# A change to a kernel

A Trainium2 kernel in Tile. Each change is traced through the code before it is run; then its result is given, and at the end why.

## The inputs

From the reference program:

~~~python
D_MODEL = 1024
BATCH = 1
SEQ = 512
DEPTH = 2
N_ATTN_HEADS = 8
HEAD_DIM = D_MODEL // 16
ATTN_DIM = N_ATTN_HEADS * HEAD_DIM
Q_BLOCK = 128
FORGET_BIAS_MEAN = 3.0
POOL_WINDOWS = (2, 4, 8, 16)
N_POOL_GROUPS = len(POOL_WINDOWS)
POOL_GROUP_DIM = D_MODEL // 8
POOL_DIM = N_POOL_GROUPS * POOL_GROUP_DIM
EVEN_IN_DIM = 3 * ATTN_DIM + N_ATTN_HEADS + POOL_DIM
EVEN_MIX_DIM = ATTN_DIM + POOL_DIM
CONV_DIM = D_MODEL
CONV_WIDTH = 31
D_FF = 2816
FFN_CONV_WIDTH = 3
EPS = 1e-6
N_EVEN = (DEPTH + 1) // 2
N_ODD = DEPTH // 2
kernel_name = "fox_pool_conformer_convffn_hybrid"
_drawn_inputs = setup_inputs
def setup_inputs(seed: int = 0) -> dict:
    key = jax.random.key(seed)
    ks = jax.random.split(key, 24)
    nrm = lambda k, shape, s: jax.random.normal(k, shape, jnp.float32) * s
    d = D_MODEL
    return {
        "x": nrm(ks[0], (BATCH, SEQ, d), 1.0),
        "even_norm_g": 1.0 + nrm(ks[1], (N_EVEN, d), 0.05),
        "even_w_in": nrm(ks[2], (N_EVEN, d, EVEN_IN_DIM), d ** -0.5),
        "even_b_f": FORGET_BIAS_MEAN + nrm(ks[3], (N_EVEN, N_ATTN_HEADS), 0.5),
        "even_q_norm_g": 1.0 + nrm(ks[4], (N_EVEN, HEAD_DIM), 0.05),
        "even_k_norm_g": 1.0 + nrm(ks[5], (N_EVEN, HEAD_DIM), 0.05),
        "even_w_pool": nrm(ks[6], (N_EVEN, N_POOL_GROUPS, POOL_GROUP_DIM, POOL_GROUP_DIM), POOL_GROUP_DIM ** -0.5),
        "even_pool_scale": 1.0 + nrm(ks[7], (N_EVEN, POOL_DIM), 0.1),
        "even_w_out": nrm(ks[8], (N_EVEN, EVEN_MIX_DIM, d), EVEN_MIX_DIM ** -0.5),
        "odd_norm_g": 1.0 + nrm(ks[9], (N_ODD, d), 0.05),
        "odd_w_pw1": nrm(ks[10], (N_ODD, d, 2 * CONV_DIM), d ** -0.5),
        "odd_dw_w": nrm(ks[11], (N_ODD, CONV_WIDTH, CONV_DIM), CONV_WIDTH ** -0.5),
        "odd_dw_b": nrm(ks[12], (N_ODD, CONV_DIM), 0.02),
        "odd_ln_g": 1.0 + nrm(ks[13], (N_ODD, CONV_DIM), 0.05),
        "odd_ln_b": nrm(ks[14], (N_ODD, CONV_DIM), 0.02),
        "odd_w_pw2": nrm(ks[15], (N_ODD, CONV_DIM, d), CONV_DIM ** -0.5),
        "ffn_norm_g": 1.0 + nrm(ks[16], (DEPTH, d), 0.05),
        "ffn_w_up": nrm(ks[17], (DEPTH, d, 2 * D_FF), d ** -0.5),
        "ffn_conv_w": nrm(ks[18], (DEPTH, FFN_CONV_WIDTH, 2 * D_FF), FFN_CONV_WIDTH ** -0.5),
        "ffn_conv_b": nrm(ks[19], (DEPTH, 2 * D_FF), 0.02),
        "ffn_w_down": nrm(ks[20], (DEPTH, D_FF, d), D_FF ** -0.5),
    }
def setup_inputs(seed=0):
    import zlib
    import numpy as np
    out = dict(_drawn_inputs(seed))
    spreads = {}
    factors = {'even_q_norm_g': 6.48,
     'even_k_norm_g': 5.615,
     'odd_dw_b': 3.219,
     'odd_ln_b': 6.405,
     'ffn_conv_b': 3.261}
    for name, (base, spread) in spreads.items():
        noise = np.random.default_rng([zlib.crc32(name.encode()), seed]).standard_normal(out[name].shape)
        drawn = base * np.exp(spread * noise) if base else spread * noise
        out[name] = __import__('jax').numpy.asarray(drawn.astype(out[name].dtype))
    for name, factor in factors.items():
        out[name] = (out[name] * factor).astype(out[name].dtype)
    return out
~~~

## The kernel

This version passes the check below. Parts that the changes do not touch are left out, as marked.

~~~python
import itertools
import math
from contextlib import ExitStack
import concourse.bass as bass
import concourse.tile as tile
from concourse import mybir
from concourse._compat import with_exitstack
from concourse.masks import make_identity
F32 = mybir.dt.float32
F32R = mybir.dt.float32r
AF = mybir.ActivationFunctionType
ALU = mybir.AluOpType
AX = mybir.AxisListType
P = 128
T = 512
D = 1024
KT = D // P
H = 8
HD = 64
TC = T // 32
NPAIR = H // 2
QB = T // P
DFF = 2816
FT = DFF // P
CW = 31
ENGINES = {"pe": mybir.EngineType.PE, "v": mybir.EngineType.DVE, "s": mybir.EngineType.Activation,
           "g": mybir.EngineType.Pool, "sp": mybir.EngineType.SP}
WINDOWS = (2, 4, 8, 16)
PAD = 16
EPS = 1e-6
MASKED = -1e30
_COLS = (
# ... lines 33 to 40 left out
NCOL = _n
FIRST = COL["odd_g"]
class Plan:
    def __init__(self, free, slots):
        self.free, self.tasks = dict(free), []
        self.slots = {k: [min(free.values())] * n for k, n in slots.items()}
    def add(self, engine, cost, key, fn, *after, lag=0.0, take=(), give=()):
        self.tasks.append((engine, cost, key, fn, after, lag, take, give))
        return len(self.tasks) - 1
# ... lines 50 to 81 left out
def hybrid_trunk(ctx: ExitStack, tc: tile.TileContext, x, prm, w_qk, w_v, w_f, w_u, w_pool,
                 w_out, w_pw1, w_dw, w_pw2, w_up, w_down, out):
    nc = tc.nc
    V, S, G, PE = nc.vector, nc.scalar, nc.gpsimd, nc.tensor
    cst = ctx.enter_context(tc.tile_pool(name="cst", bufs=1))
    per = ctx.enter_context(tc.tile_pool(name="per", bufs=1))
    wp = ctx.enter_context(tc.tile_pool(name="wp", bufs=3))
    ps = ctx.enter_context(tc.tile_pool(name="ps", bufs=1, space=bass.MemoryType.PSUM))
    BANKS = {"ps": 3, "s": 4, "o": 1}
    def bank(tag="ps"):
        return ps.tile([P, T], F32, tag=tag, name="bank", bufs=BANKS[tag])
    turn = itertools.cycle(["ps", "s", "ps", "s", "ps", "s", "s", "o"])
    pt = cst.tile([P, NCOL], F32, name="pt")
    res = {"x": per.tile([P, KT, T], F32, tag="x", name="xr")}
    def col(name, i=0, n=1):
        c = COL[name] + i
        return pt[:, c:c + n]
    ones_m = cst.tile([P, P], F32, name="ones_m")
    V.memset(ones_m, 1.0 / D)
    eps = cst.tile([P, 1], F32, name="eps")
    V.memset(eps, EPS)
    warm = cst.tile([P, 1], F32, name="warm")
    S.activation(out=warm, in_=eps, func=AF.Copy)
    ident = cst.tile([P, P], F32, name="ident")
    make_identity(nc, ident)
    def load_raw(src, shape):
        raw = wp.tile([P, *shape], F32, tag="wr", name="raw", bufs=3)
        nc.sync.dma_start(out=raw, in_=src)
        return raw
    def w_high(raw, shape):
        wh = wp.tile([P, *shape], F32R, tag="wh", name="wh", bufs=3)
        S.activation(out=wh, in_=raw, func=AF.Copy)
        return wh
    def w_low(raw, wh, shape, on=V):
        wl = wp.tile([P, *shape], F32R, tag="wl", name="wl", bufs=3)
        on.tensor_tensor(out=wl, in0=raw, in1=wh.bitcast(F32), op=ALU.subtract)
        return wl
    def load_parts(raw, shape, on=V):
        wh = w_high(raw, shape)
        return wh, w_low(raw, wh, shape, on)
    def load(src, shape, on=V):
        return load_parts(load_raw(src, shape), shape, on)
    def products(acc, terms, first=True, last=True):
        n = len(terms)
        for i, (ah, al, bh, bl) in enumerate(terms):
            PE.matmul(acc, lhsT=ah, rhs=bh, start=(first and i == 0), stop=False)
            PE.matmul(acc, lhsT=ah, rhs=bl, start=False, stop=False)
            PE.matmul(acc, lhsT=al, rhs=bh, start=False, stop=(last and i == n - 1))
    def split(src, h, l, g=None):
        if g is None:
            S.activation(out=h, in_=src, func=AF.Copy)
            V.tensor_tensor(out=l, in0=src, in1=h.bitcast(F32), op=ALU.subtract)
        else:
            S.activation(out=h, in_=src, func=AF.Identity, scale=g)
            V.scalar_tensor_tensor(out=l, in0=src, scalar=g, in1=h.bitcast(F32),
                                   op0=ALU.mult, op1=ALU.subtract)
    def fold(src, pool):
        t = pool.tile([P, TC, 32], F32, tag="tt", name="fold")
        V.transpose(out=t.rearrange("p a b -> p (a b)"), in_=src)
        return t[:, :, 0:1]
    def unfold(dst, src):
        V.transpose(out=dst.rearrange("p (a b) -> p a b", b=32), in_=src.to_broadcast([P, TC, 32]))
    def inv_sqrt(src, pool, n=TC):
        r = pool.tile([P, 2 * TC, 1], F32, tag="r16", name="r16", bufs=2)[:, 0:n]
        S.activation(out=r, in_=src, func=AF.Sqrt, bias=eps)
        V.reciprocal(out=r, in_=r)
        return r
    class Normed:
        def __init__(self, gname, goff, tmp):
            self.g, self.goff, self.tmp = gname, goff, tmp
            self.h = per.tile([P, KT, T], F32R, tag="xh", name="xh")
            self.l = per.tile([P, KT, T], F32R, tag="xl", name="xl")
            self.s = per.tile([P, T], F32, tag="ssum", name="ssum")
            self.r = per.tile([P, T], F32, tag="rstd", name="rstd")
        def add(self, k):
            split(res["x"][:, k], self.h[:, k], self.l[:, k], col(self.g, self.goff + k))
            if k == 0:
                S.activation(out=self.s, in_=res["x"][:, k], func=AF.Square)
            else:
                sq = self.tmp.tile([P, T], F32, tag="tt", name="sq")
                S.activation(out=sq, in_=res["x"][:, k], func=AF.Square)
                V.tensor_tensor(out=self.s, in0=self.s, in1=sq, op=ALU.add)
        def finish(self):
            ms = bank("o")
            PE.matmul(ms, lhsT=ones_m, rhs=self.s, start=True, stop=True)
            m16 = fold(ms, self.tmp)
            r16 = inv_sqrt(m16, self.tmp)
            unfold(self.r, r16)
            return m16, r16
    def residual(acc, n, nxt):
        xn = res["x"][:, n]
        V.tensor_tensor(out=xn, in0=acc, in1=xn, op=ALU.add)
        if nxt is None:
            nc.sync.dma_start(out=out[:, n], in_=xn)
        else:
            nxt.add(n)
    own = [slice(0, HD), slice(HD, P)]
    def even_layer(next_norm):
        with tc.tile_pool(name="att", bufs=1) as at, tc.tile_pool(name="att2", bufs=2) as a2, \
                tc.tile_pool(name="att4", bufs=4) as a4:
            idle = bank("o")
            for _ in range(11):
                PE.matmul(idle[:, 0:P], lhsT=ones_m, rhs=ones_m, start=True, stop=True)
            nc.sync.dma_start(out=pt[:, :FIRST], in_=prm[:, :FIRST])
            first_w = (w_f, w_qk[4], w_qk[0])
            raws = [wp.tile([P, KT, P], F32, tag="wr", name="raw", bufs=3) for _ in first_w]
            parts = [(wp.tile([P, KT, P], F32R, tag="wh", name="wh", bufs=3),
                      wp.tile([P, KT, P], F32R, tag="wl", name="wl", bufs=3)) for _ in first_w]
            K2 = KT // 2
            nrm = Normed("even_g", 0, a4)
            accs0 = [bank() for _ in first_w]
            nc.sync.dma_start(out=res["x"][:, 0], in_=x[:, 0])
            for k0 in (0, K2):
                half = slice(k0, k0 + K2)
                for raw, w in zip(raws, first_w):
                    nc.sync.dma_start(out=raw[:, half], in_=w[:, half])
                for k in range(k0 + 1, min(k0 + K2 + 1, KT)):
                    nc.sync.dma_start(out=res["x"][:, k], in_=x[:, k])
            nc.sync.dma_start(out=pt[:, FIRST:], in_=prm[:, FIRST:])
            for k in range(KT):
                nrm.add(k)
                if k % K2 == 0:
                    half = slice(k, k + K2)
                    for raw, (wh, wl) in zip(raws, parts):
                        S.activation(out=wh[:, half], in_=raw[:, half], func=AF.Copy)
                        V.tensor_tensor(out=wl[:, half], in0=raw[:, half],
                                        in1=wh[:, half].bitcast(F32), op=ALU.subtract)
                for acc, (wh, wl) in zip(accs0, parts):
                    products(acc, [(wh[:, k], wl[:, k], nrm.h[:, k], nrm.l[:, k])],
                             first=(k == 0), last=(k == KT - 1))
            def steps(acc, wh, wl):
                for k in range(KT):
                    products(acc, [(wh[:, k], wl[:, k], nrm.h[:, k], nrm.l[:, k])],
                             first=(k == 0), last=(k == KT - 1))
                    yield
            def project(wh, wl):
                acc = bank()
                for _ in steps(acc, wh, wl):
                    pass
                return acc
            m16, r16 = nrm.finish()
            eps_x = at.tile([P, TC, 1], F32, name="eps_x")
            V.tensor_scalar(out=eps_x, in0=m16, scalar1=EPS, scalar2=EPS * EPS - EPS,
                            op0=ALU.mult, op1=ALU.add)
            rtok = at.tile([P, QB, 1], F32, name="rtok")
# ... lines 227 to 230 left out
            at.tile([P, 40], F32, name="gap0")
            ones_h = at.tile([P, P], F32, name="ones_h")
# ... lines 233 to 235 left out
            qg8 = at.tile([P, 1], F32, name="qg8")
            V.tensor_scalar(out=qg8, in0=col("q_g"), scalar1=1.0 / math.sqrt(HD), scalar2=None,
                            op0=ALU.mult)
            at.tile([P, 56], F32, name="gap1")
            ident_r = at.tile([P, P], F32R, name="ident_r")
            V.tensor_copy(out=ident_r, in_=ident)
            msk = at.tile([P, P], F32, name="msk")
# ... lines 243 to 245 left out
            msk_r = at.tile([P, P], F32R, name="msk_r")
            V.tensor_copy(out=msk_r, in_=msk)
            oth = [own[1], own[0]]
            qB = [at.tile([P, 2, T], F32R, name=f"qB{i}") for i in range(2)]
            f = at.tile([P, T], F32, tag="k0", name="f")
            V.tensor_tensor(out=f, in0=accs0[0], in1=nrm.r, op=ALU.mult)
            e = at.tile([P, T + 64], F32, tag="u", name="e")[:, 0:T]
# ... lines 253 to 258 left out
            c = at.tile([P, T], F32, tag="mx", name="c")
            V.memset(e, 1.0)
            V.tensor_tensor_scan(out=c, data0=e, data1=f, initial=0.0, op0=ALU.mult, op1=ALU.add)
            ch = at.tile([P, T], F32R, tag="mxh", name="ch")
            cl = at.tile([P, T], F32R, tag="mxl", name="cl")
            split(c, ch, cl)
            ch, cl = ch.bitcast(F32), cl.bitcast(F32)
            def rows_of(out, i):
                t = a4.tile([P, T], F32, tag="tt", name="rows")
                V.tensor_scalar(out=t, in0=ch, scalar1=col("rows", 3 * i),
                                scalar2=col("rows", 3 * i + 2), op0=ALU.mult, op1=ALU.add)
                V.scalar_tensor_tensor(out=out, in0=cl, scalar=col("rows", 3 * i + 1), in1=t,
                                       op0=ALU.mult, op1=ALU.add)
            rows_q = a4.tile([P, T], F32, tag="tt", name="rows_q")
# ... lines 273 to 276 left out
            rows_k = at.tile([P, T], F32, tag="k0", name="rows_k")
            rows_of(rows_k, 1)
            vhl = per.tile([P, KT, T], F32R, tag="x", name="vhl")
            vh, vl = vhl[:, 0:QB], vhl[:, QB:]
            def values():
                accs = [bank(t) for t in ("s",) * 4]
                for j in range(KT // 2):
                    wh, wl = load(w_v[:, 2 * j:2 * j + 2], [2, T])
                    for t in range(QB):
                        tk = slice(t * P, (t + 1) * P)
                        products(accs[t], [(nrm.h[:, k, tk], nrm.l[:, k, tk], wh[:, k - 2 * j],
                                            wl[:, k - 2 * j]) for k in (2 * j, 2 * j + 1)],
                                 first=(j == 0), last=(j == KT // 2 - 1))
                for t in range(QB):
                    split(accs[t], vh[:, t], vl[:, t], rtok[:, t])
            mh = at.tile([P, KT, T], F32R, name="mh")
            ml = at.tile([P, KT, T], F32R, name="ml")
            def square(acc):
                sq = a4.tile([P, T], F32, tag="tt", name="sq")
                S.activation(out=sq, in_=acc, func=AF.Square)
                return sq
            def mean_square(sq):
                ms = bank("o")
                PE.matmul(ms, lhsT=ones_h, rhs=sq, start=True, stop=True)
                return fold(ms, a4)
            def qk_finish(pr, acc_k, acc_q, m_k, m_q):
                m = at.tile([P, 4, TC, 1], F32, tag="m", name="m")[:, 0:2]
                V.tensor_tensor(out=m[:, 0], in0=m_k, in1=eps_x, op=ALU.add)
                V.tensor_tensor(out=m[:, 1], in0=m_q, in1=eps_x, op=ALU.add)
                r = inv_sqrt(m.rearrange("p a b o -> p (a b) o"), a4, 2 * TC)
                nrmd = []
                for i, (acc, g) in enumerate(((acc_k, col("k_g")), (acc_q, qg8))):
                    t = a4.tile([P, T], F32, tag="tt", name="fac")
                    unfold(t, r[:, i * TC:(i + 1) * TC])
                    V.scalar_tensor_tensor(out=t, in0=acc, scalar=g, in1=t, op0=ALU.mult,
                                           op1=ALU.mult)
                    nrmd.append(t)
                    yield
                kn, qn = nrmd
                kA = a2.tile([P, 2, T], F32R, tag="kA", name="kA")
                kB = a2.tile([P, 2, T], F32R, tag="kB", name="kB")
                qA = a2.tile([P, 2, T], F32R, tag="qA", name="qA")
                for b in range(2):
                    o, p = own[b], oth[b]
                    S.activation(out=kA[o, b], in_=kn[o], func=AF.Copy)
                    S.activation(out=qA[o, b], in_=qn[o], func=AF.Copy)
                    S.activation(out=qA[p, b], in_=qn[o], func=AF.Copy)
                    V.tensor_tensor(out=kA[p, b], in0=kn[o], in1=kA[o, b].bitcast(F32),
                                    op=ALU.subtract)
                    V.tensor_tensor(out=qB[pr % 2][o, b], in0=qn[o], in1=qA[o, b].bitcast(F32),
                                    op=ALU.subtract)
                    yield
                    G.tensor_copy(out=kB[o, b], in_=kA[o, b].bitcast(F32))
                    V.tensor_scalar(out=kB[p, b], in0=rows_k[p],
                                    scalar1=col("head", 2 * pr + b)[p], scalar2=None,
                                    op0=ALU.mult)
                    yield
                ready[pr] = kA, kB, qA, qB[pr % 2]
            def pool_mix(g, acc):
                w = WINDOWS[g]
                u = at.tile([P, T + 64], F32, tag="u", name="u")[:, 0:PAD + T]
                G.memset(u[:, 0:PAD], 0.0)
                V.tensor_tensor(out=u[:, PAD:], in0=acc, in1=nrm.r, op=ALU.mult)
                yield
                cur, sh = u, 1
                while sh < w:
                    nx = a2.tile([P, PAD + T], F32, tag="us", name="us")
# ... lines 344 to 349 left out
                mx = at.tile([P, T], F32, tag="mx", name="mx")
# ... lines 351 to 357 left out
                xh = at.tile([P, T], F32R, tag="mxh", name="mxh")
                xl = at.tile([P, T], F32R, tag="mxl", name="mxl")
                split(mx, xh, xl)
                wh, wl = load(w_pool[:, g], [P])
                for _ in range(4):
                    yield
                acc = bank()
                products(acc, [(wh, wl, xh, xl)])
                split(acc, mh[:, NPAIR + g], ml[:, NPAIR + g], col("pool_scale", g))
            def out_step(job, k, first, last):
                acc, wh, wl = job
                products(acc, [(wh[:, k], wl[:, k], mh[:, k], ml[:, k])], first, last)
            ready, started, did = {}, [], []
            EARLY = [(n, k) for k in (4, 5, 0, 1, 6, 2) for n in range(2)]
            EARLY += [(2, k) for k in (4, 5, 6, 0, 1, 2, 7)]
            jobs = [("k", 2), ("q", 2), ("u", 0), ("k", 3), ("q", 3), ("u", 1), ("u", 2),
                    ("u", 3)]
            source = {"k": lambda i: w_qk[4 + i], "q": lambda i: w_qk[i], "u": lambda i: w_u[i]}
            def fill():
                def fetch(n):
                    return load(source[jobs[n][0]](jobs[n][1]), [KT, P], G)
                later = [(1, finish1)]
                acc, sq, ms = {}, {}, {}
                w = fetch(0)
                for n, (kind, i) in enumerate(jobs):
                    nxt_w = fetch(n + 1) if n + 1 < len(jobs) else None
                    acc[kind] = bank()
                    for _ in steps(acc[kind], *w):
                        yield
                        later = [(t - 1, f) for t, f in later
                                 if t > 1 or next(f, later) is not later]
                    w = nxt_w
                    if kind == "u":
                        later.append((1, pool_mix(i, acc["u"])))
                        continue
                    sq[kind] = square(acc[kind])
                    def stats(kind=kind, i=i, got=dict(acc), sq=sq[kind]):
                        ms[kind] = mean_square(sq)
                        yield
                        if kind == "q":
                            yield from qk_finish(i, got["k"], got["q"], ms["k"], ms["q"])
                    later.append((3, stats()))
                for n, k in EARLY:
                    if n == 2 and later:
                        for _, f in later:
                            for _ in f:
                                yield
                        later = []
                    if n == len(started):
                        started.append((bank(), *load(w_out[n], [KT, P], G)))
                        did.append([])
                    out_step(started[n], k, not did[n], False)
                    did[n].append(k)
                    yield
                    later = [(t - 1, f) for t, f in later
                             if t > 1 or next(f, later) is not later]
                for _, f in later:
                    for _ in f:
                        yield
            m_k, m_q = mean_square(square(accs0[1])), mean_square(square(accs0[2]))
            for _ in qk_finish(0, accs0[1], accs0[2], m_k, m_q):
                pass
            values()
            accs1 = [project(*load(source[t](1), [KT, P])) for t in "kq"]
            m_k, m_q = mean_square(square(accs1[0])), mean_square(square(accs1[1]))
            finish1 = qk_finish(1, accs1[0], accs1[1], m_k, m_q)
            def logits(pr, b, qb):
                kA, kB, qA, qb_ = ready[pr]
                n = (qb + 1) * P
                tk = slice(qb * P, n)
                s = bank("s")
                sn = s[:, 0:n]
                PE.matmul(sn, lhsT=qA[:, b, tk], rhs=kA[:, b, 0:n], start=True, stop=False)
                PE.matmul(sn, lhsT=qb_[:, b, tk], rhs=kB[:, b, 0:n], start=False, stop=False)
                PE.matmul(s[:, tk], lhsT=ident_r, rhs=msk_r, start=False, stop=True)
                nm = a4.tile([P, 1], F32, tag="nm", name="nm")
                V.tensor_reduce(out=nm, in_=sn, axis=AX.X, op=ALU.max, negate=True)
                p = a4.tile([P, T], F32, tag="p", name="p", bufs=3)
                z = a4.tile([P, 1], F32, tag="z", name="z")
                S.activation(out=p[:, 0:n], in_=sn, func=AF.Exp, bias=nm, accum_out=z)
                V.reciprocal(out=z, in_=z)
                V.tensor_scalar(out=p[:, 0:n], in0=p[:, 0:n], scalar1=z, scalar2=None,
                                op0=ALU.mult)
                return p
            def turned(p, qb, ph, pl):
                pT = bank("s")
                for j in range(qb + 1):
                    PE.transpose(pT[:, j * P:(j + 1) * P], p[:, j * P:(j + 1) * P], ident)
                at_ = slice(qb, 4 * qb + 1, 3)
                with tc.high_priority():
                    split(pT[:, 0:(qb + 1) * P].rearrange("p (j q) -> p j q", q=P), ph[:, at_],
                          pl[:, at_])
            def weighted(pr, b, ph, pl):
                acc = bank("o")
                vc = slice(pr * P, (pr + 1) * P)
                for j in range(QB):
                    blk = slice(4 * j, 3 * j + QB)
                    products(acc[:, j * P:T], [(vh[:, j, vc], vl[:, j, vc], ph[:, blk], pl[:, blk])],
                             first=(j == 0), last=(j == QB - 1))
                split(acc[own[b]], mh[own[b], pr], ml[own[b], pr])
            PACE = 2.3
# ... lines 459 to 461 left out
            with tc.manual_schedule(engines={mybir.EngineType.PE}):
                pend = [logits(*items[0]), logits(*items[1])]
                after = None
                for i, (pr, b, qb) in enumerate(items):
                    if qb == QB - 1:
                        ph = at.tile([P, 13, P], F32R, tag="ph", name="ph")
                        pl = at.tile([P, 13, P], F32R, tag="pl", name="pl")
                    ahead = items[min(i + 2, len(items) - 1)]
                    while done < PACE * (i + 1) or ahead[0] not in ready:
                        done += 1
                        if next(fl, 0) == 0:
                            break
                    if i + 2 < len(items):
                        pend.append(logits(*ahead))
                    if after is not None:
                        weighted(*after)
                        after = None
                    turned(pend.pop(0), qb, ph, pl)
                    if qb == 0:
                        after = pr, b, ph, pl
                weighted(*after)
                for _ in fl:
                    pass
            res["x"] = per.tile([P, KT, T], F32, tag="x", name="xr")
            for k in range(KT):
                nc.sync.dma_start(out=res["x"][:, k], in_=x[:, k])
            nxt = next_norm()
            for n in range(KT):
                job = started[n] if n < len(started) else (bank(next(turn)),
                                                    *load(w_out[n], [KT, P]))
                done_k = did[n] if n < len(did) else []
                order = [k for k in (4, 5, 6, 0, 1, 2, 7, 3) if k not in done_k]
                for k in order:
                    out_step(job, k, not done_k and k == order[0], k == order[-1])
                residual(job[0], n, nxt)
            nxt.finish()
            return nxt
    FOURS = (0, 2, 1, 5, 3, 4, 5, 5)
    ON_G = (14, 11, 10, 9, 8, 5, 3, 2)
    APART = (0, 1, 2, 4, 5, 6, 7)
    ON_PE = 4
    def odd_layer(nrm, next_norm):
        with tc.tile_pool(name="cnv", bufs=1) as cv, tc.tile_pool(name="cnv2", bufs=2) as c2, \
                tc.tile_pool(name="cnv4", bufs=4) as c4, \
                tc.tile_pool(name="cnv6", bufs=6) as c6, \
                tc.tile_pool(name="cnvd", bufs=2, space=bass.MemoryType.DRAM) as dr:
            v = cv.tile([P, KT, T], F32, name="v")
            ones_t = cv.tile([P, P], F32R, name="ones_t")
            w4 = cv.tile([P, KT * 32], F32, name="w4")
            nc.sync.dma_start(out=w4, in_=w_dw)
            eye = cv.tile([P, 2, 32], F32, name="eye")[:, 0:1]
# ... lines 513 to 515 left out
            stack = [cv.tile([P, 4, CW + T], F32, name=f"stack{i}") for i in range(2)]
            for st in stack:
                G.memset(st[:, :, 0:CW], 0.0)
            sv = cv.tile([P, T], F32, name="sv")
            sq = cv.tile([P, T], F32, name="sqs")
            mus = cv.tile([P, T], F32, name="mus")
            rs = cv.tile([P, T], F32, name="rs")
            zh = cv.tile([P, KT, T], F32R, name="zh")
            dg = cv.tile([P, sum(FOURS), 4, 32], F32, tag="zl", name="dg")
# ... lines 525 to 530 left out
                                    in0=eye.to_broadcast([P, n, 32]),
                                    in1=wi.to_broadcast([P, n, 32]), op=ALU.mult)
            V.memset(rs[:, 0:P], -1.0 / P)
            V.tensor_copy(out=ones_t, in_=rs[:, 0:P])
            v0, v0h, v0l = mus, zh[:, KT - 2], zh[:, KT - 1]
            plan = Plan({"pe": 0.0, "v": -4.0, "s": -4.0, "g": -4.0, "sp": -12.0},
                        {"raw": 3, "wh": 3, "wl": 3, "ps": 3, "s": 4, "o": 1, "a": 2, "tt": 2,
                         "u": 4, "d": 2, "stack0": 1, "stack1": 1, "y2": 2, "tap": 6})
            add = plan.add
            r_known = add(None, 0.0, 0.0, None, lag=5.0)
            squares, gemms = {}, []
            def conv(i, pivot, sums):
                mine = {}
                s0, s1 = 4 * FOURS[i], 4 * FOURS[i] + ON_G[i]
                y = v[:, i]
                def wcol(s):
                    return col("dw_w", i * CW + CW - 1 - s)
                def shifted(s):
                    return mine["u"][:, CW - s:CW - s + T]
                def gemm(j):
                    tag = ("ps", "ps", "ps", "o")[(2 * i + j) % 4]
                    def raw():
                        mine["raw", j] = load_raw(w_pw1[2 * i + j], [KT, P])
                    def high():
                        mine["wh", j] = w_high(mine["raw", j], [KT, P])
                    def low():
                        mine["wl", j] = w_low(mine["raw", j], mine["wh", j], [KT, P])
                    def mm():
                        mine["acc", j] = bank(tag)
                        wh, wl = mine["wh", j], mine["wl", j]
                        products(mine["acc", j], [(wh[:, k], wl[:, k], nrm.h[:, k], nrm.l[:, k])
                                                  for k in range(KT)])
                    key = i + 0.4 * j
                    t = add("sp", 1.0, key - 9.0, raw, lag=3.3, take=["raw"])
                    t = add("s", 1.05, key - 9.0, high, t, take=["wh"])
                    t = add("v", 1.25, key - 9.0, low, t, take=["wl"], give=["raw"])
                    gemms.append(add("pe", 5.44, key - 6.2, mm, t, take=[tag], give=["wh", "wl"]))
                    return gemms[-1], tag
                def times_r(j):
                    mine["g", j] = c2.tile([P, T], F32, tag="tt", name="ab") if j else \
                        mine["acc", 0]
                    V.tensor_tensor(out=mine["g", j], in0=mine["acc", j], in1=nrm.r, op=ALU.mult)
                def sigmoid():
                    S.activation(out=mine["g", 1], in_=mine["g", 1], func=AF.Sigmoid)
                def zeros():
                    mine["u"] = c4.tile([P, CW + T], F32, tag="u", name="u")
                    G.memset(mine["u"][:, 0:CW], 0.0)
                def gated():
                    V.tensor_tensor(out=mine["u"][:, CW:], in0=mine["g", 0], in1=mine["g", 1],
                                    op=ALU.mult)
# ... lines 581 to 587 left out
                def spill():
                    mine["d"] = dr.tile([P, 3 + T], F32, tag="d", name="d")
                    nc.sync.dma_start(out=mine["d"], in_=mine["u"][:, CW - 3:])
                def fetch(n):
                    nc.sync.dma_start(out=stack[i % 2][fourth[n], :, CW:],
                                      in_=mine["d"][:, 3 - n:3 - n + T].rearrange(
                                          "(g c) t -> c g t", c=32))
                def mean(n):
                    if n == 0:
                        mine["c"] = bank("s")
                    PE.matmul(mine["c"], lhsT=ones_t, rhs=(v0h, v0l)[n], start=(n == 0), stop=False)
                def four(m):
                    for g in range(4):
                        PE.matmul(mine["c"][fourth[g]], lhsT=dg[:, sum(FOURS[:i]) + m, g],
                                  rhs=stack[i % 2][:, g, CW - 4 * m:CW - 4 * m + T],
                                  start=False, stop=(m == FOURS[i] - 1))
# ... lines 604 to 617 left out
                def begin_g():
                    mine["y2"] = c2.tile([P, T], F32, tag="y2", name="y2")
                    S.activation(out=mine["y2"], in_=shifted(s0), func=AF.Identity,
                                 scale=wcol(s0), bias=col("dw_b", i))
                def tap_s(s):
                    mine[s] = c6.tile([P, T], F32, tag="tap", name="tap")
                    S.activation(out=mine[s], in_=shifted(s), func=AF.Identity, scale=wcol(s))
                def tap_g(s):
                    G.tensor_tensor(out=mine["y2"], in0=mine["y2"], in1=mine[s], op=ALU.add)
# ... lines 627 to 631 left out
                def begin_v(s):
                    mine["e"] = bank("s")
                    S.activation(out=mine["e"], in_=shifted(s), func=AF.Identity, scale=wcol(s))
                def tap_v(s):
                    acc = mine["e" if i in APART else "c"]
                    V.scalar_tensor_tensor(out=acc, in0=shifted(s), scalar=wcol(s), in1=acc,
                                           op0=ALU.mult, op1=ALU.add)
# ... lines 639 to 646 left out
                add(None, 0.0, 0.0, None, *used, give=["u"])
                def total(out, acc, y2):
                    V.tensor_tensor(out=out, in0=mine[acc], in1=y2, op=ALU.add)
                def square():
                    squares[i] = c2.tile([P, T], F32, tag="a", name="sq")
                    S.activation(out=squares[i], in_=y, func=AF.Square)
# ... lines 653 to 671 left out
                def high():
                    S.activation(out=v0h, in_=v0, func=AF.Copy)
                def low():
                    V.tensor_tensor(out=v0l, in0=v0, in1=v0h.bitcast(F32), op=ALU.subtract)
                def first_mean():
                    mine["c"] = bank("s")
                    PE.matmul(mine["c"], lhsT=ones_t, rhs=v0h, start=True, stop=False)
                    PE.matmul(mine["c"], lhsT=ones_t, rhs=v0l, start=False, stop=True)
# ... lines 680 to 692 left out
            ms = {}
            def summed(name, tag, what, first, last):
                if first:
                    ms[name] = bank(tag)
                PE.matmul(ms[name], lhsT=ones_m, rhs=what(), start=first, stop=last)
# ... lines 698 to 714 left out
            zl = cv.tile([P, KT, T], F32R, tag="zl", name="zl")
            def less_mean(k):
                V.tensor_tensor(out=v[:, k], in0=v[:, k], in1=mus, op=ALU.subtract)
            def parts_of(k):
                y, g, b = v[:, k], col("ln_g", k), col("ln_b", k)
                V.tensor_tensor(out=y, in0=y, in1=rs, op=ALU.mult)
                S.activation(out=zh[:, k], in_=y, func=AF.Silu, scale=g, bias=b)
                S.activation(out=y, in_=y, func=AF.Silu, scale=g, bias=b)
            def low_part(k):
                V.tensor_tensor(out=zl[:, k], in0=v[:, k], in1=zh[:, k].bitcast(F32),
                                op=ALU.subtract)
            with tc.manual_schedule(engines={ENGINES["v"]}):
                mu16 = fold(mu, c2)
                var = cv.tile([P, TC, 1], F32, name="var")
# ... lines 729 to 733 left out
                less_mean(0)
                r16 = inv_sqrt(var, c2)
                unfold(rs, r16)
                parts_of(0)
                for k in range(1, KT):
# ... lines 739 to 743 left out
                low_part(KT - 1)
            nxt = next_norm()
            K2 = KT // 2
            def half(n, k0):
                w = load(w_pw2[n:n + 2, :, k0:k0 + K2].rearrange("n p k c -> p n k c"), [2, K2, P])
                return [[(w[0][:, i, k], w[1][:, i, k], zh[:, k0 + k], zl[:, k0 + k])
                         for k in range(K2)] for i in range(2)]
            terms = half(0, 0) + half(2, 0) + half(4, 0)
            accs = [bank(t) for t in ("ps", "ps", "s", "s", "s", "s")]
            for _ in range(20):
                PE.matmul(accs[0][:, 0:P], lhsT=ones_m, rhs=squares[KT - 1][:, 0:P], start=True,
                          stop=True)
            for k in range(K2):
                for n in range(6):
                    ah, al, bh, _ = terms[n][k]
                    PE.matmul(accs[n], lhsT=ah, rhs=bh, start=(k == 0), stop=False)
                    PE.matmul(accs[n], lhsT=al, rhs=bh, start=False, stop=False)
                for n in range(6):
                    ah, _, _, bl = terms[n][k]
                    PE.matmul(accs[n], lhsT=ah, rhs=bl, start=False, stop=False)
            for n in (0, 2, 4):
                terms = half(n, K2)
                for i in range(2):
                    products(accs[n + i], terms[i], first=False)
                    residual(accs[n + i], n + i, nxt)
            for n in (6, 7):
                wh, wl = load(w_pw2[n], [KT, P])
                acc = bank("ps")
                products(acc, [(wh[:, k], wl[:, k], zh[:, k], zl[:, k]) for k in range(KT)])
                residual(acc, n, nxt)
            nxt.finish()
            return nxt
    FAST = tuple(range(6))
    USED = (0, 6, 6, 6)
    HT = T // 2
    halves = [slice(0, HT), slice(HT, T)]
    def ffn(layer, nrm, next_norm):
        with tc.tile_pool(name="ffn", bufs=1) as fp:
            ah = fp.tile([P, FT, T], F32R, name="ah")
            al = fp.tile([P, FT, T], F32R, name="al")
            with tc.tile_pool(name="ffn2", bufs=2) as f2:
                up(layer, nrm, ah, al, f2)
            with tc.tile_pool(name="ffnt", bufs=1) as ft:
                return down(layer, ah, al, ft, next_norm)
    def up(layer, nrm, ah, al, f2):
        for i in range(FT):
            ys = []
            for j in range(2):
                wh, wl = load(w_up[layer, 2 * i + j], [KT, P])
                acc = bank(next(turn))
                products(acc, [(wh[:, k], wl[:, k], nrm.h[:, k], nrm.l[:, k])
                               for k in range(KT)])
                ct = layer * 2 * FT + j * FT + i
                u = f2.tile([P, T], F32, tag="tt", name="u")
                V.tensor_tensor(out=u, in0=acc, in1=nrm.r, op=ALU.mult)
                y = f2.tile([P, T], F32, tag=f"y{j}", name="y")
                S.activation(out=y, in_=u, func=AF.Identity, scale=col("cv_w", 3 * ct + 2),
                             bias=col("cv_b", ct))
                for s in (1, 2):
                    V.scalar_tensor_tensor(out=y[:, s:], in0=u[:, 0:T - s],
                                           scalar=col("cv_w", 3 * ct + 2 - s), in1=y[:, s:],
                                           op0=ALU.mult, op1=ALU.add)
                ys.append(y)
            S.activation(out=ys[0], in_=ys[0], func=AF.Silu)
            V.tensor_tensor(out=ys[0], in0=ys[0], in1=ys[1], op=ALU.mult)
            split(ys[0], ah[:, i], al[:, i])
    def down(layer, ah, al, ft, next_norm):
        near = [per.tile([P, 4, 4, HT], F32R, tag=t, name=f"t_{t}") for t in ("xh", "xl")]
        far = [ft.tile([P, 2, 4, HT], F32R, name=f"t_far{i}") for i in range(2)]
        parts_of = [[t[:, f] for t in near] if f < 4 else [t[:, f - 4] for t in far]
                    for f in range(len(FAST))]
        def differences(f):
            k = 2 * FAST[f]
            r = ft.tile([P, 6, HT], F32, tag="r", name="r")
            flat = r.rearrange("p a t -> p (a t)")
            V.tensor_tensor(out=flat[:, 0:2 * T].rearrange("p (k t) -> p k t", k=2),
                            in0=ah[:, k:k + 2].bitcast(F32), in1=al[:, k:k + 2].bitcast(F32),
                            op=ALU.add)
            V.tensor_tensor(out=r[:, 4:6], in0=r[:, 0:1].to_broadcast([P, 2, HT]), in1=r[:, 1:3],
                            op=ALU.subtract)
            V.tensor_tensor(out=r[:, 2], in0=r[:, 2], in1=r[:, 4], op=ALU.subtract)
            V.tensor_tensor(out=r[:, 3], in0=r[:, 3], in1=r[:, 2], op=ALU.subtract)
            split(r[:, 2:6], *parts_of[f])
        def fast(p, f, o, e, first_e, last_e):
            j = FAST[f]
            raw = wp.tile([P, 8, P], F32, tag="wr", name="raw", bufs=3)
            nc.sync.dma_start(out=raw[:, 0:4].rearrange("p (n k) c -> p n k c", n=2),
                              in_=w_down[layer, 2 * p:2 * p + 2, :, 2 * j:2 * j + 2].rearrange(
                                  "n p k c -> p n k c"))
            V.tensor_tensor(out=raw[:, 4:6], in0=raw[:, 0:1].to_broadcast([P, 2, P]),
                            in1=raw[:, 1:3], op=ALU.add)
            V.tensor_tensor(out=raw[:, 6], in0=raw[:, 4], in1=raw[:, 2], op=ALU.add)
            V.tensor_tensor(out=raw[:, 7], in0=raw[:, 6], in1=raw[:, 3], op=ALU.add)
            wh, wl = load_parts(raw[:, 1:8], [7, P])
            th, tl = parts_of[f]
            def b(k, half):
                return ah[:, 2 * j + k, halves[half]], al[:, 2 * j + k, halves[half]]
            def t(i):
                return th[:, i], tl[:, i]
            for i, (bh, bl), acc, half in (
                    (1, b(0, 1), e[0], 0), (5, t(0), e[0], 1), (3, t(2), e[1], 0),
                    (4, t(3), e[1], 1), (6, b(1, 0), o[1], 0), (2, b(1, 1), o[1], 1),
                    (0, t(1), o[0], 1)):
                products(acc[:, halves[half]], [(wh[:, i], wl[:, i], bh, bl)],
                         first_e and i in (1, 3), last_e and i in (5, 4))
        def plain(p, ks, o, first, last):
            for n in range(2):
                w = load(w_down[layer, 2 * p + n][:, ks[0]:ks[-1] + 1], [len(ks), P])
                products(o[n], [(w[0][:, i], w[1][:, i], ah[:, k], al[:, k])
                                for i, k in enumerate(ks)], first, last)
        def combine(p, e):
            x0, x1 = res["x"][:, 2 * p], res["x"][:, 2 * p + 1]
            r = ft.tile([P, 6, HT], F32, tag="r", name="qd")
            q, d = r[:, 0:2].rearrange("p a t -> p (a t)"), r[:, 2:4]
            S.activation(out=q[:, halves[0]], in_=e[0][:, halves[0]], func=AF.Copy)
            V.tensor_tensor(out=q[:, halves[1]], in0=e[0][:, halves[1]], in1=q[:, halves[0]],
                            op=ALU.subtract)
# ... lines 861 to 868 left out
            V.tensor_tensor(out=x0h, in0=x0h, in1=d[:, 1:2].to_broadcast([P, 2, HT]), op=ALU.add)
            V.tensor_tensor(out=x0[:, halves[0]], in0=e[1][:, halves[0]], in1=x0[:, halves[0]],
                            op=ALU.add)
        nxt = None
        for p in range(KT // 2):
            o = [bank(next(turn)) for _ in range(2)]
            use = list(range(USED[p]))
            e = [bank(next(turn)) for _ in use[:2]]
            ks = list(range(2 * len(use), FT))
            cuts = ((0, 4, 8, 12, 16, 19, 22), (0, 4, 8, 10), (0, 2, 10), (0, 2, 10))[p]
            blocks = [ks[a:b] for a, b in zip(cuts, cuts[1:])]
            for i, ks in enumerate(blocks[:-1]):
                plain(p, ks, o, i == 0, False)
                if p == 0:
                    differences(i)
            if p == 0:
                differences(len(blocks) - 1)
            for f in use:
                fast(p, f, o, e, f == 0, f == use[-1])
                if p == KT // 2 - 1 and f == 3:
                    nxt = next_norm and next_norm()
                    for n in range(2 * p if nxt else 0):
                        nxt.add(n)
            if use:
                combine(p, e)
            plain(p, blocks[-1], o, False, True)
            for n in range(2 * p, 2 * p + 2):
                xn = res["x"][:, n]
                V.tensor_tensor(out=xn, in0=o[n % 2], in1=xn, op=ALU.add)
                if next_norm is None:
                    nc.sync.dma_start(out=out[:, n], in_=xn)
                elif nxt is not None:
                    nxt.add(n)
        if nxt is not None:
            nxt.finish()
        return nxt
    tmp = ctx.enter_context(tc.tile_pool(name="tmp", bufs=2))
    n1 = even_layer(lambda: Normed("ffn_g", 0, tmp))
    n2 = ffn(0, n1, lambda: Normed("odd_g", 0, tmp))
    n3 = odd_layer(n2, lambda: Normed("ffn_g", KT, tmp))
    ffn(1, n3, None)
def _tiles(w, order=None):
    k, n = w.shape
    t = w.reshape(k // P, P, n // P, P).transpose(2, 1, 0, 3)
    return t if order is None else t[order]
def _columns(v):
    return v.reshape(-1, P).T
def kernel(**inputs):
# ... lines 917 to 921 left out
    A = H * HD
# ... lines 923 to 933 left out
    prm = {
        "even_g": _columns(a["even_norm_g"]), "odd_g": _columns(a["odd_norm_g"]),
        "ffn_g": _columns(a["ffn_norm_g"]),
        "q_g": np.concatenate([a["even_q_norm_g"][0]] * 2)[:, None],
        "k_g": np.concatenate([a["even_k_norm_g"][0]] * 2)[:, None],
        "b_f": b_f, "pool_scale": _columns(a["even_pool_scale"]),
        "dw_b": _columns(a["odd_dw_b"]), "ln_g": _columns(a["odd_ln_g"]),
# ... lines 941 to 960 left out
        "w_out": _tiles(a["even_w_out"][0]),
# ... lines 962 to 964 left out
        "w_up": np.stack([_tiles(w, fpairs) for w in a["ffn_w_up"]]),
# ... lines 966 to 969 left out
    for name, arr in arrays.items():
        arr = np.ascontiguousarray(arr)
        given[f"in_{name}"] = arr
        args.append(nc.dram_tensor(f"in_{name}", arr.shape, mybir.dt.from_np(arr.dtype),
                                   kind="ExternalInput").ap())
    args.append(nc.dram_tensor("out_0", (P, KT, T), F32, kind="ExternalOutput").ap())
# ... lines 976 to 981 left out
~~~

## The check

Each version is built for the chip and then run in the instruction-level simulator with its race detector on. The run must end, and the outputs must be finite and agree with the reference within bounds. A version can fail by a data race, a semaphore race, a deadlock, NaN or inf, wrong values, a read of memory that it has not written, or a refusal by the build. The simulator fills memory that was never written with NaN and refuses most reads of bytes that still belong to an earlier tile. Tile gives a tile its slot at its first write; tiles of one tag take their slots in the order in which the code first writes them, while other ready work may be reordered; a deadlock over slots is found when the kernel is built.

## Change 1, to the kernel above

~~~diff
--- before.py
+++ after.py
@@ -161,10 +161,12 @@
                 sq = self.tmp.tile([P, T], F32, tag="tt", name="sq")
                 S.activation(out=sq, in_=res["x"][:, k], func=AF.Square)
                 V.tensor_tensor(out=self.s, in0=self.s, in1=sq, op=ALU.add)
+        def total(self):
+            self.ms = bank("o")
+            PE.matmul(self.ms, lhsT=ones_m, rhs=self.s, start=True, stop=True)
         def finish(self):
-            ms = bank("o")
-            PE.matmul(ms, lhsT=ones_m, rhs=self.s, start=True, stop=True)
-            m16 = fold(ms, self.tmp)
+            self.total()
+            m16 = fold(self.ms, self.tmp)
             r16 = inv_sqrt(m16, self.tmp)
             unfold(self.r, r16)
             return m16, r16
@@ -368,10 +370,10 @@
                 acc, wh, wl = job
                 products(acc, [(wh[:, k], wl[:, k], mh[:, k], ml[:, k])], first, last)
             ready, started, did = {}, [], []
-            EARLY = [(n, k) for k in (4, 5, 0, 1, 6, 2) for n in range(2)]
-            EARLY += [(2, k) for k in (4, 5, 6, 0, 1, 2, 7)]
-            jobs = [("k", 2), ("q", 2), ("u", 0), ("k", 3), ("q", 3), ("u", 1), ("u", 2),
-                    ("u", 3)]
+            EARLY = [(n, k) for k in (7, 6, 0, 1, 5, 2) for n in range(2)]
+            EARLY += [(2, k) for k in (7, 6, 5, 0, 1, 2, 4)]
+            jobs = [("k", 2), ("q", 2), ("u", 3), ("k", 3), ("q", 3), ("u", 2), ("u", 1),
+                    ("u", 0)]
             source = {"k": lambda i: w_qk[4 + i], "q": lambda i: w_qk[i], "u": lambda i: w_u[i]}
             def fill():
                 def fetch(n):
@@ -397,6 +399,7 @@
                         if kind == "q":
                             yield from qk_finish(i, got["k"], got["q"], ms["k"], ms["q"])
                     later.append((3, stats()))
+                w = [load(w_out[0], [KT, P], G)]
                 for n, k in EARLY:
                     if n == 2 and later:
                         for _, f in later:
@@ -404,8 +407,11 @@
                                 yield
                         later = []
                     if n == len(started):
-                        started.append((bank(), *load(w_out[n], [KT, P], G)))
+                        started.append((bank(), *(w.pop() if n < 2 else load_parts(raw, [KT, P]))))
                         did.append([])
+                        if n == 0:
+                            w.append(load(w_out[1], [KT, P], G))
+                            raw = load_raw(w_out[2], [KT, P])
                     out_step(started[n], k, not did[n], False)
                     did[n].append(k)
                     yield
@@ -482,19 +488,23 @@
                 weighted(*after)
                 for _ in fl:
                     pass
+            raws = [load_raw(w_out[3], [KT, P])]
             res["x"] = per.tile([P, KT, T], F32, tag="x", name="xr")
             for k in range(KT):
                 nc.sync.dma_start(out=res["x"][:, k], in_=x[:, k])
+                if k in (1, 3):
+                    raws.append(load_raw(w_out[len(raws) + 3], [KT, P]))
             nxt = next_norm()
             for n in range(KT):
-                job = started[n] if n < len(started) else (bank(next(turn)),
-                                                    *load(w_out[n], [KT, P]))
+                if n >= len(started):
+                    raw = raws.pop(0) if raws else load_raw(w_out[n], [KT, P])
+                    started.append((bank(next(turn)), *load_parts(raw, [KT, P])))
+                job = started[n]
                 done_k = did[n] if n < len(did) else []
-                order = [k for k in (4, 5, 6, 0, 1, 2, 7, 3) if k not in done_k]
+                order = [k for k in (7, 6, 5, 0, 1, 2, 4, 3) if k not in done_k]
                 for k in order:
                     out_step(job, k, not done_k and k == order[0], k == order[-1])
                 residual(job[0], n, nxt)
-            nxt.finish()
             return nxt
     FOURS = (0, 2, 1, 5, 3, 4, 5, 5)
     ON_G = (14, 11, 10, 9, 8, 5, 3, 2)
@@ -537,8 +547,21 @@
                         {"raw": 3, "wh": 3, "wl": 3, "ps": 3, "s": 4, "o": 1, "a": 2, "tt": 2,
                          "u": 4, "d": 2, "stack0": 1, "stack1": 1, "y2": 2, "tap": 6})
             add = plan.add
-            r_known = add(None, 0.0, 0.0, None, lag=5.0)
-            squares, gemms = {}, []
+            squares, gemms, norm16 = {}, [], {}
+            def root(first):
+                if first:
+                    norm16["r"] = nrm.tmp.tile([P, 2 * TC, 1], F32, tag="r16", name="r16",
+                                               bufs=2)[:, 0:TC]
+                    S.activation(out=norm16["r"], in_=norm16["m"], func=AF.Sqrt, bias=eps)
+                else:
+                    V.reciprocal(out=norm16["r"], in_=norm16["r"])
+                    unfold(nrm.r, norm16["r"])
+            t = add(None, 0.0, 0.0, None, lag=4.9)
+            t = add("pe", 0.9, -6.0, nrm.total, t, take=["o"])
+            t = add("v", 0.75, -9.0, lambda: norm16.update(m=fold(nrm.ms, nrm.tmp)), t,
+                    give=["o"])
+            t = add("s", 0.4, -9.0, lambda: root(True), t)
+            r_known = add("v", 1.0, -9.0, lambda: root(False), t)
             def conv(i, pivot, sums):
                 mine = {}
                 s0, s1 = 4 * FOURS[i], 4 * FOURS[i] + ON_G[i]
@@ -771,7 +794,6 @@
                 acc = bank("ps")
                 products(acc, [(wh[:, k], wl[:, k], zh[:, k], zl[:, k]) for k in range(KT)])
                 residual(acc, n, nxt)
-            nxt.finish()
             return nxt
     FAST = tuple(range(6))
     USED = (0, 6, 6, 6)
@@ -786,13 +808,19 @@
             with tc.tile_pool(name="ffnt", bufs=1) as ft:
                 return down(layer, ah, al, ft, next_norm)
     def up(layer, nrm, ah, al, f2):
+        def projected(n, tag=None):
+            wh, wl = load(w_up[layer, n], [KT, P])
+            acc = bank(tag or next(turn))
+            products(acc, [(wh[:, k], wl[:, k], nrm.h[:, k], nrm.l[:, k]) for k in range(KT)])
+            return acc
+        with tc.manual_schedule(engines={mybir.EngineType.PE}):
+            early = [projected(0, "ps")]
+            nrm.finish()
+            early.append(projected(1, "s"))
         for i in range(FT):
             ys = []
             for j in range(2):
-                wh, wl = load(w_up[layer, 2 * i + j], [KT, P])
-                acc = bank(next(turn))
-                products(acc, [(wh[:, k], wl[:, k], nrm.h[:, k], nrm.l[:, k])
-                               for k in range(KT)])
+                acc = early.pop(0) if early else projected(2 * i + j)
                 ct = layer * 2 * FT + j * FT + i
                 u = f2.tile([P, T], F32, tag="tt", name="u")
                 V.tensor_tensor(out=u, in0=acc, in1=nrm.r, op=ALU.mult)
@@ -875,7 +903,8 @@
             use = list(range(USED[p]))
             e = [bank(next(turn)) for _ in use[:2]]
             ks = list(range(2 * len(use), FT))
-            cuts = ((0, 4, 8, 12, 16, 19, 22), (0, 4, 8, 10), (0, 2, 10), (0, 2, 10))[p]
+            cuts = ((0, 4, 8, 12, 16, 19, 22), (0, 4, 8, 10), (0, 4, 8, 10),
+                    (0, 4, 10))[p]
             blocks = [ks[a:b] for a, b in zip(cuts, cuts[1:])]
             for i, ks in enumerate(blocks[:-1]):
                 plain(p, ks, o, i == 0, False)
@@ -899,8 +928,6 @@
                     nc.sync.dma_start(out=out[:, n], in_=xn)
                 elif nxt is not None:
                     nxt.add(n)
-        if nxt is not None:
-            nxt.finish()
         return nxt
     tmp = ctx.enter_context(tc.tile_pool(name="tmp", bufs=2))
     n1 = even_layer(lambda: Normed("ffn_g", 0, tmp))
~~~

### Trace

1. The hunks in order.
 - `Normed.total` is split from `finish`: bank tag "o", `self.ms`.
 - `EARLY` and `jobs` are renumbered: `mh` indices 4..7, `w_u`, `w_pool`.
 - `fill` gets `w=[load(w_out[0])]`, an early `load(w_out[1])` and `raw = load_raw(w_out[2])`: tags wr, wh, wl.
 - The even tail preloads `w_out[3..5]` into `raws`, grows `started`, and drops `nxt.finish()`.
 - The odd layer replaces the pure-lag `r_known` by four planned tasks: tag "o", tmp tags "tt" and "r16".
 - The odd tail drops `finish`.
 - `up` gets `projected`, with two early accumulators and `nrm.finish()` in a PE manual schedule.
 - `cuts` changes for p=2 and p=3.
 - `down` drops `finish`.

2. Does every Normed still get `r` before it is read? The first is still finished by `m16, r16 = nrm.finish()`, whose return is unchanged. n1 and n3 go to `ffn`, where `up` calls `nrm.finish()` before `in1=nrm.r`. n2 goes to `odd_layer`, where `root(False)` runs `unfold(nrm.r, ...)`. The last `ffn` has `next_norm` None. All four are covered. `self.s` comes from `add(0..7)`, and every add is emitted before `total`: residuals 0..7 in the even and odd tails, and in `down` the first six at f==3 and the last two at the end.

3. The renumbering. `pool_mix(g)` writes `mh[:, NPAIR + g]`, so jobs u3,u2,u1,u0 write 7,6,5,4. The old order 4,5,6,7 maps to 7,6,5,4 in `EARLY` and in `order`. Is 5 written before `EARLY` reads it? `u1` is followed by `u0` with 8 steps, and 5 is read at EARLY trips 9 and 10. Window 4 takes two doublings, fewer than window 8 formerly in that place. `mh[4]` is read for n=2 only at its last k, after the `if n == 2 and later` drain. The pairs 0, 1, 2 keep their positions in `EARLY`, so `weighted` is emitted as far ahead as before: 64 job steps, then k=2 at steps 75 and 76, while the item loop's pace ends near 73.6. Index 3 is taken only in the tail. pool_mix is partly left out, so its exact yields are not guessed.

4. PSUM "ps" (3) in `fill`. pool_mix(3) now has four doublings and starts in k3's steps. With one yield per doubling and four before `acc = bank()`, its bank falls in q3's steps, live with k3 and q3: three, while u3's own accumulator was consumed at its first step. Its `split` is emitted at once, so u2 finds a slot. Later, u0's accumulator, `started[0]` and pool_mix(1)'s bank make at most three, and u0's is read at the first EARLY advance. `started[0]`, `started[1]` and pool_mix(0) make three; the drain precedes `started[2]`. No trip needs a fourth bank.

5. Weight slots (3 each). The first-write order of wh near the end is u0, pool2, pool1, w_out0, w_out1, pool0, w_out2. The started weights stay live to the tail. Could pool0 find only slots held to the tail? When it loads, w_out0 and w_out1 hold two; the third is released by pool1's product, which is emitted without needing pool0. w_out2's high part comes at n==2, after the drain, in pool0's slot. In wr, `raw` for w_out[2] is held from n==0 to n==2; w_out1's raw drains through its own wh and wl, and pool0's raw takes w_out0's slot. No cycle appears.

6. Names in `fill`. At n=0 `w.pop()` gives w_out0; then `w.append(load(w_out[1]...))` and `raw` are set; at n=1 pop gives w_out1; at n=2 `load_parts(raw, ...)`. `len(started)` at those entries is 0, 1, 2. The earlier `w` is None after the job loop, and rebinding it is harmless. Each name is set before its read.

7. Even tail. `raws` has length 1 at k=1, so `w_out[4]`; length 2 at k=3, so `w_out[5]`. The loop takes n=3,4,5 from `raws.pop(0)` and n=6,7 from `load_raw(w_out[n])`. `started` grows, but `did` stays 3 long, so for n≥3 `done_k` is empty and `order[0]` = 7 carries start. n=3's wh waits for w_out0, released by n=0's two remaining out_steps, which need only `mh`. The x loads on SP wait for `vhl` readers, all work already emitted whose weights are ahead on SP; raw 3 waits for earlier splits only. The chain ends without a loop.

8. Odd plan. `nrm.total` takes "o" and the fold gives it; the next taker in `gemm` is (2i+j)%4==3, that is i=1, j=1. The tasks chain through `t`, so `norm16["m"]` and `nrm.ms` exist before `root(True)`. `S.activation(... func=AF.Sqrt, bias=eps)` and the reciprocal repeat `inv_sqrt` on [P,16,1]. The fold reads PSUM on VectorE, which is legal, with a single tensor input. The tmp tags "tt" and "r16" have two slots and hold one new tile each; earlier `sq` tiles are consumed. The method `nrm.total` and conv's local `total(out, acc, y2)` are different names. Is `times_r` after `r_known`? The printed part keeps `r_known` as a handle; conv and issue are partly left out, and the handle's meaning, a task index, is unchanged.

9. `up`. PE order: product 0 into "ps", `ms` into "o", product 1 into "s". `finish` needs `self.s` from residuals, which product 0 also needs through `nrm.h`. Then `early.pop(0)` serves i=0, j=0 and 1; `projected(2)` onwards use `turn`. `early` is consumed before the tag matters again.

10. `turn` phase: 5 used in even, 42 in up, so `down` begins at 47, i.e. 7 mod 8. p=0: o, ps. p=1: s, ps, s, ps. p=2: s, s, o, ps. p=3: s, ps, s, ps. Maxima are two s, two ps and one o per p, within 4, 3, 1. `down` ends at 61, i.e. 5, so the second layer repeats. Does "o" held through p=0 block a norm? No `finish` runs inside `down` now, and odd's `total` comes after its release.

11. `cuts`: for p=2 the list is 12..21, cut 4,4,2; for p=3 4,6. All ten are covered, `len(ks)` ≤ 6 fits the [8,P] slot, the first block carries start and `blocks[-1]` carries stop after `fast`, whose `o` products add with start false. The Trainium skill's PSUM page says that first_mm clears the bits of the whole bank. Only the opening block issues it for an `o` bank; the two starts in each `e` bank's group are unchanged.

12. Weighing. Nothing certain was found. The riskiest new access is `in1=nrm.r` in the odd layer, closed by `r_known = add("v", 1.0, -9.0, lambda: root(False), t)`. Second is the slot juggling in `fill`, closed by the drain at n==2. A residual chance remains of a build-time slot deadlock hidden in unseen scheduling lines. The forecast is a pass.

Verdict before the run: it passes the check (chance of passing: 83 in 100).

### Result

The version passed the check. It also gave the right result on a Trainium2 chip.

## Why change 1 passed

A near version deadlocked:

~~~text
DeadlockException: Deadlock detected!
Tile bank_6433 (needed by I-6434, InstMatmult from kernel.py::166) is waiting for a slot of tag 'o' of pool 'ps' (bufs=1); all of that tag's slots are held by bank_6408.
Tile wh_6647 (needed by I-6648, InstActivation from kernel.py::113) is waiting for a slot of tag 'wh' (without tag= or offset=, a tile's tag is its name) of pool 'wp' (bufs=3); all of that tag's slots are held by wh_6443, wh_6528, wh_6606.
Tile raw_6760 (needed by I-6761, InstDMACopy from kernel.py::109) is waiting for a slot of tag 'wr' of pool 'wp' (bufs=3); all of that tag's slots are held by raw_6645, raw_6682, raw_6723.
[cut]
~~~

From that version to this one:

~~~diff
--- before.py
+++ after.py
@@ -809,13 +809,13 @@
                 return down(layer, ah, al, ft, next_norm)
     def up(layer, nrm, ah, al, f2):
-        def projected(n):
+        def projected(n, tag=None):
             wh, wl = load(w_up[layer, n], [KT, P])
-            acc = bank(next(turn))
+            acc = bank(tag or next(turn))
             products(acc, [(wh[:, k], wl[:, k], nrm.h[:, k], nrm.l[:, k]) for k in range(KT)])
             return acc
         with tc.manual_schedule(engines={mybir.EngineType.PE}):
-            early = [projected(0)]
+            early = [projected(0, "ps")]
             nrm.finish()
-            early.append(projected(1))
+            early.append(projected(1, "s"))
         for i in range(FT):
             ys = []
~~~

The place most easily broken is `up`, where `nrm.finish()` now follows product 0 inside a PE manual schedule. `BANKS` gives tag "o" one bank, and `total` needs it. Product 0's accumulator is released only by `in0=acc, in1=nrm.r`, and `nrm.r` comes from `finish`. So product 0 must not hold "o".

The near version took `bank(next(turn))`. By the printed uses, the even tail takes 5 tags, `up` 44 and `down` 14: 63 in all, 7 modulo 8. The second `ffn` therefore starts on the eighth entry, "o". The message agrees: `bank_6433`, needed by the matmul I-6434, waits for tag 'o' while `bank_6408` holds it, likely product 0's accumulator. The `wh_6647` and `raw_6760` waits are likely loads queued behind that. In the first `ffn` the phase was 5, tag "s", so nothing closed there.

`early = [projected(0, "ps")]` and `projected(1, "s")` remove the dependence on phase. Before the change, `finish` and its `fold` stood at the end of `even_layer` and `odd_layer`, ahead of `up`; an "o" accumulator in `up` then needed no later statistic to be read.

The deciding rule, from the code and the message: a tile that waits for a one-slot tag must not be needed to free that slot.

The trace in hindsight. The forecast was right. Step 9 decided it, by placing product 0 in "ps", `ms` in "o" and product 1 in "s". It did not ask what `next(turn)` would have given, and step 12 ranked the odd layer's `nrm.r` and `fill` above it.

Step 11 is false in "the two starts in each `e` bank's group": `i in (1, 3)` gives one start to `e[0]` (i=1) and one to `e[1]` (i=3).

Steps 3, 4 and 8 rested partly on left-out lines: the length of `items`, `pool_mix`'s yields, and how `conv` uses `r_known`. The pass settles the doubt about slot deadlocks for this build.

To carry over. When a statistic that needs a one-slot PSUM tag is moved behind work whose accumulator tag comes from a running cycle, count that cycle to every call, the second layer's included, and check that the accumulator waiting for the statistic cannot hold its bank.
